# A change to a kernel

A Trainium2 kernel in Tile. Each change is traced through the code before it is run; then its result is given, and at the end why.

## The inputs

From the reference program:

~~~python
D_MODEL = 1024
BATCH = 1
SEQ = 512
DEPTH = 2
HEAD_DIM = 64
EPS = 1e-6
LRU_WIDTH = D_MODEL // 2
LRU_BLOCKS = 8
LRU_BLOCK = LRU_WIDTH // LRU_BLOCKS
LRU_CONV = 4
LRU_C = 8.0
SB_HEADS = 8
SB_WIDTH = SB_HEADS * HEAD_DIM
Q_BLOCK = 128
N_EVEN_SPLITS = 5
SWA_HEADS = D_MODEL // HEAD_DIM
SWA_KV_HEADS = 4
SWA_GROUP = SWA_HEADS // SWA_KV_HEADS
WINDOW = 128
D_FF = 2816
FFN_CONV = 3
N_EVEN = (DEPTH + 1) // 2
N_ODD = DEPTH // 2
kernel_name = "hybrid_rglru_stickbreak_swasink_convffn"
_drawn_inputs = setup_inputs
def setup_inputs(seed: int = 0) -> dict:
    key = jax.random.key(seed)
    ks = iter(jax.random.split(key, 40))
    def nrm(shape, scale):
        return jax.random.normal(next(ks), shape, jnp.float32) * scale
    d = D_MODEL
    u = jax.random.uniform(next(ks), (N_EVEN, LRU_WIDTH), jnp.float32, minval=0.9, maxval=0.999)
    a0 = u ** (1.0 / LRU_C)
    lam = jnp.log(a0) - jnp.log1p(-a0)
    return {
        "x": nrm((BATCH, SEQ, d), 1.0),
        "c": nrm((BATCH, d), 1.0),
        "ada_w": nrm((DEPTH, d, 6 * d), 0.5 * d ** -0.5),
        "ada_b": nrm((DEPTH, 6 * d), 0.02),
        "norm_mix_g": 1.0 + nrm((DEPTH, d), 0.02),
        "norm_ffn_g": 1.0 + nrm((DEPTH, d), 0.02),
        "ev_w_in": nrm((N_EVEN, d, N_EVEN_SPLITS * LRU_WIDTH), d ** -0.5),
        "ev_conv_w": nrm((N_EVEN, LRU_CONV, LRU_WIDTH), LRU_CONV ** -0.5),
        "ev_conv_b": nrm((N_EVEN, LRU_WIDTH), 0.02),
        "ev_wa": nrm((N_EVEN, LRU_BLOCKS, LRU_BLOCK, LRU_BLOCK), LRU_BLOCK ** -0.5),
        "ev_ba": nrm((N_EVEN, LRU_WIDTH), 0.02),
        "ev_wx": nrm((N_EVEN, LRU_BLOCKS, LRU_BLOCK, LRU_BLOCK), LRU_BLOCK ** -0.5),
        "ev_bx": nrm((N_EVEN, LRU_WIDTH), 0.02),
        "ev_lam": lam,
        "ev_qn_g": 1.0 + nrm((N_EVEN, HEAD_DIM), 0.02),
        "ev_kn_g": 1.0 + nrm((N_EVEN, HEAD_DIM), 0.02),
        "ev_w_out": nrm((N_EVEN, LRU_WIDTH + SB_WIDTH, d), (LRU_WIDTH + SB_WIDTH) ** -0.5),
        "od_w_in": nrm((N_ODD, d, (SWA_HEADS + 2 * SWA_KV_HEADS) * HEAD_DIM), d ** -0.5),
        "od_qn_g": 1.0 + nrm((N_ODD, HEAD_DIM), 0.02),
        "od_kn_g": 1.0 + nrm((N_ODD, HEAD_DIM), 0.02),
        "od_sinks": nrm((N_ODD, SWA_HEADS), 1.0),
        "od_w_out": nrm((N_ODD, SWA_HEADS * HEAD_DIM, d), (SWA_HEADS * HEAD_DIM) ** -0.5),
        "ffn_w_gate": nrm((DEPTH, d, D_FF), d ** -0.5),
        "ffn_w_up": nrm((DEPTH, d, D_FF), d ** -0.5),
        "ffn_conv_w": nrm((DEPTH, FFN_CONV, D_FF), FFN_CONV ** -0.5),
        "ffn_conv_b": nrm((DEPTH, D_FF), 0.02),
        "ffn_w_down": nrm((DEPTH, D_FF, d), D_FF ** -0.5),
    }
def setup_inputs(seed=0):
    import zlib
    import numpy as np
    out = dict(_drawn_inputs(seed))
    spreads = {}
    factors = {'norm_mix_g': 8.0,
     'norm_ffn_g': 6.561,
     'ev_conv_b': 3.915,
     'ev_ba': 8.0,
     'ev_bx': 8.0,
     'ev_qn_g': 8.0,
     'ev_kn_g': 8.0,
     'od_qn_g': 8.0,
     'od_kn_g': 8.0,
     'od_sinks': 64.0,
     'ffn_conv_b': 8.0}
    for name, (base, spread) in spreads.items():
        noise = np.random.default_rng([zlib.crc32(name.encode()), seed]).standard_normal(out[name].shape)
        drawn = base * np.exp(spread * noise) if base else spread * noise
        out[name] = __import__('jax').numpy.asarray(drawn.astype(out[name].dtype))
    for name, factor in factors.items():
        out[name] = (out[name] * factor).astype(out[name].dtype)
    return out
~~~

## The kernel

This version passes the check below. Parts that the changes do not touch are left out, as marked.

~~~python
from contextlib import ExitStack
import numpy as np
import concourse.bass as bass
import concourse.tile as tile
from concourse import mybir
from concourse._compat import with_exitstack
F32 = mybir.dt.float32
F32R = mybir.dt.float32r
BF16 = mybir.dt.bfloat16
AF = mybir.ActivationFunctionType
ALU = mybir.AluOpType
P = 128
S = 512
D = 1024
KC = D // P
NB = S // P
DFF = 2816
NFF = DFF // P
PLAIN = (NFF, 4)
PAIRS = [tuple(range(n, NFF, 2)) for n in PLAIN]
NWS = [4 * len(p) + 3 for p in PAIRS]
DOWN_AT = ((9, 17), (10, 18))
EPS = 1e-6
NEG = -1.0e30
_COLS = {}
# ... lines 26 to 32 stand in the diff
    _COLS[_name] = (_n, _w)
    _n += _w
NCOLS = _n
UNITS = {}
_u = 0
for _name, _w in (
    ("l0_qk", 8), ("l0_v", 4), ("l0_xr", 4), ("l0_gr", 4), ("l0_outA", 4), ("l0_outB", 4),
    ("g0", PLAIN[0]), ("u0", PLAIN[0]),
    ("l1_k", 2), ("l1_v", 2), ("l1_q", 8), ("l1_outA", 4), ("l1_outB", 4), ("g1", PLAIN[1]), ("u1", PLAIN[1]),
    ("d0", 16), ("d1", 16),
):
    UNITS[_name] = _u
    _u += _w
NUNITS = _u
# ... lines 47 to 57 stand in the diff
    wpool = ctx.enter_context(tc.tile_pool(name="wpool", bufs=4))
    work = ctx.enter_context(tc.tile_pool(name="work", bufs=2))
    pmm = ctx.enter_context(tc.tile_pool(name="pmm", bufs=4, space=bass.MemoryType.PSUM))
    paux = ctx.enter_context(tc.tile_pool(name="paux", bufs=8 - 4, space=bass.MemoryType.PSUM))
    def mm_bank(name):
        return pmm.tile([P, 512], F32, tag="mm", name=name)
    def aux_bank(name):
        return paux.tile([P, 512], F32, tag="aux", name=name)
    def bank(sel, name):
        return aux_bank(name) if sel else mm_bank(name)
    def raw_tile(name):
        return wpool.tile([P, 1024], F32, tag="raw", name=name, bufs=3)
    def pin(i):
        return tc.keep_in_program_order(i)
    c_s = const.tile([P, D], F32, name="c_s")
    col = const.tile([P, NCOLS], F32, name="col")
    x = const.tile([P, KC, S], F32, name="x")
    hpool = ctx.enter_context(tc.tile_pool(name="hpool", bufs=1))
    def h_tiles(name):
        return [hpool.tile([P, KC, S], F32R, tag=f"h{i}", name=f"{name}_{i}") for i in range(2)]
    hh, hl = h_tiles("h0")
    cs = const.tile([P, 128 + 256 + 66], F32, name="cs")
    csb = const.tile([P, 256], BF16, name="csb")
# ... lines 81 to 85 left out
    ones = const.tile([P, P], F32, name="ones")
    zero = const.tile([P, 1], F32, name="zero")
    epst = const.tile([P, 1], F32, name="epst")
    gg = const.tile([P, 2], F32, name="gg")
    s8 = const.tile([P, 8], F32, name="s8")
    nsink = const.tile([P, 16], F32, name="nsink")
    dummy = const.tile([P, 1], F32, name="dummy")
    nsh = const.tile([P, KC], F32, name="nsh")
    nc.sync.dma_start(c_s, cvec.to_broadcast([P, D]))
    V.memset(ones, 1.0 / D)
    V.memset(zero, 0.0)
    V.memset(epst, EPS)
    def head_sums(st, s, c, i=0, first=True, last=True):
        PE.matmul(st[32 * c:32 * c + 32], eblk[:, 32 - i:64 - i], s, start=first, stop=last,
                  tile_position=(0, 32 * c))
    def head_columns(dst, st, nc_, name):
        n = 32 * nc_
        msb = work.tile([P, S], F32, tag="sd", name=f"msb_{name}", bufs=1)
        V.tensor_copy(msb[:n], st[:n])
        tq = aux_bank(f"tq_{name}")
        for t in range(NB):
            PE.transpose(tq[:, t * P:t * P + n], msb[:n, t * P:(t + 1) * P], ident[:n, :n])
        tv = tq.rearrange("p (t c i) -> p t c i", t=NB, c=4)[:, :, :nc_, :dst.shape[3]]
        A.activation(dst, tv, AF.Sqrt, bias=epst)
        V.reciprocal(dst, dst)
    def head_spread(b, d, c):
        e = work.tile([P, NB, P], F32, tag="sq", name=f"e_{c}")
        ev = e.rearrange("p t (i k) -> p t i k", i=2)
        src = d[:, :, c, 0:2].unsqueeze(3).to_broadcast([P, NB, 2, 64])
        A.activation(ev, src, AF.Copy)
        for t in range(NB):
            PE.matmul(b[:, t * P:(t + 1) * P], e[:, t], ident, start=True, stop=True)
    def C(name, i=0, w=1):
        o, n = _COLS[name]
        assert i + w <= n
        return col[:, o + i:o + i + w]
    def fetch(i):
        raw = raw_tile(f"raw_{i}")
        nc.sync.dma_start(raw, wu[i])
        return raw
    def prep(i, raw=None, pin=lambda i: i, into=None):
        raw = raw or fetch(i)
        if into is None:
            into = [wpool.tile([P, 1024], F32R, tag=t, name=f"{t}_{i}") for t in ("whi", "wlo")]
        hi, lo = into
        pin(A.activation(hi, raw, AF.Copy))
        pin(V.tensor_tensor(out=lo, in0=raw, in1=hi.bitcast(F32), op=ALU.subtract))
# ... lines 133 to 140 left out
    def prefetch(ahead, pin=lambda i: i):
        while pending and len(ready) < ahead:
            key = pending.pop(0)
            ready[key] = prep(key, None, pin)
    def take(key, ahead=3, pin=lambda i: i):
        if key in spare:
            return spare.pop(key)
        prefetch(1, pin)
        r = ready.pop(key)
        prefetch(ahead, pin)
        return r
    def unit(name, i=0):
        return UNITS[name] + i
    def split(dst_hi, dst_lo, src, pin=lambda i: i):
        pin(A.activation(dst_hi, src, AF.Copy))
        pin(V.tensor_tensor(out=dst_lo, in0=src, in1=dst_hi.bitcast(F32), op=ALU.subtract))
    def copy(on_act, dst, src):
        if on_act:
            A.activation(dst, src, AF.Copy)
        else:
            V.tensor_copy(dst, src)
    def mm3(out, whi, wlo, rhi, rlo, first, last):
        PE.matmul(out, whi, rhi, start=first, stop=False)
        PE.matmul(out, whi, rlo, start=False, stop=False)
# ... lines 165 to 171 stand in the diff
        return t
    def ada_col(l, s, m, t):
# ... lines 174 to 189 stand in the diff
        g = C(("nfg" if ffn else "nmg") + str(l), m, w)
        V.scalar_tensor_tensor(
            out=gs[:, 2 * l + ffn, m:m + w], in0=ada_ap(l, 4 if ffn else 1, m, w), scalar=1.0,
            in1=g, op0=ALU.add, op1=ALU.mult)
    class Norm:
        def __init__(self, l, ffn):
            self.l, self.ffn, self.tag = l, ffn, f"{l}_{ffn}"
            self.acc = work.tile([P, S], F32, tag="acc", name=f"acc_{self.tag}", bufs=1)
            self.r = None
            self.place = None
        def square(self, m, sl, pin=lambda i: i):
            if m == 0:
                A.activation(self.acc[:, sl], x[:, 0, sl], AF.Square)
                return
            s = work.tile([P, S], F32, tag="sq", name=f"sq_{self.tag}_{m}_{sl.start}")
            pin(A.activation(s[:, sl], x[:, m, sl], AF.Square))
            V.tensor_tensor(out=self.acc[:, sl], in0=self.acc[:, sl], in1=s[:, sl], op=ALU.add)
        def rstd(self, sl, parts=None, pin=lambda i: i, b=None):
            parts = parts or [self.acc[:, sl]]
            self.b = b or aux_bank(f"ms_{self.tag}_{sl.start}")
            n = 2 * len(parts)
            for i, a_ in enumerate(parts):
                for j in range(2):
                    k = 2 * i + j
                    pin(PE.matmul(self.b[:, j:j + 1], a_[:, j * P:(j + 1) * P], ones[:, 0:1], start=k == 0, stop=k == n - 1))
            self.d = work.tile([P, 2], F32, tag="sd2", name=f"sd_{self.tag}_{sl.start}")
            pin(A.activation(self.d, self.b[:, 0:2], AF.Sqrt, bias=epst))
            pin(V.reciprocal(self.d, self.d))
        def spread(self, pin=lambda i: i):
            for j in range(2):
                pin(PE.matmul(self.b[:, 256 + j * P:256 + (j + 1) * P], self.d[:, j:j + 1].to_broadcast([P, P]), ident,
                              start=True, stop=True))
            return self.b[:, 256:512]
        def keep(self, b, sl, pin=lambda i: i):
            if self.r is None:
                self.r = work.tile([P, S], F32, tag="rstd", name=f"rstd_{self.tag}", bufs=1)
            pin(A.activation(self.r[:, sl], b, AF.Copy))
        def chunk(self, m, sl, r=None, pin=lambda i: i, between=lambda: None, then=lambda w: None):
            l, ffn = self.l, self.ffn
            if self.place is None:
                t = work.tile([P, S], F32, tag="ht", name=f"ht_{self.tag}_{m}_{sl.start}")[:, sl]
            else:
                t = self.place(m, sl)
            pin(V.scalar_tensor_tensor(out=t, in0=x[:, m, sl], scalar=gs[:, 2 * l + ffn, m:m + 1],
                                       in1=self.r[:, sl] if r is None else r, op0=ALU.mult, op1=ALU.mult))
            w = between()
            sh = ada_ap(l, 3 if ffn else 0, m)
            pin(A.activation(hh[:, m, sl], t, AF.Identity, bias=sh))
            then(w)
            pin(V.scalar_tensor_tensor(out=hl[:, m, sl], in0=t, scalar=sh, in1=hh[:, m, sl].bitcast(F32),
                                       op0=ALU.add, op1=ALU.subtract))
            return w
        def half(self, sl, pin=lambda i: i):
            with tc.high_priority():
                b = self.spread(pin)
                for m in range(KC):
                    self.chunk(m, sl, b)
        def start(self, sl, pin=lambda i: i):
            with tc.high_priority():
# ... lines 249 to 251 left out
    def proj(bank, w, sl=FULL):
        for k in range(KC):
            ws = slice(k * P, (k + 1) * P)
            mm3(bank[:, sl], w[0][:, ws], w[1][:, ws], hh[:, k, sl], hl[:, k, sl], k == 0, k == KC - 1)
    def add_x(bank, l, s, m, sl):
        V.scalar_tensor_tensor(out=x[:, m, sl], in0=bank[:, sl], scalar=ada_ap(l, s, m), in1=x[:, m, sl],
                               op0=ALU.mult, op1=ALU.add)
    keep = ctx.enter_context(tc.tile_pool(name="keep", bufs=1))
# ... lines 260 to 262 left out
    pers = lay0.enter_context(tc.tile_pool(name="l0", bufs=1))
    q2 = [pers.tile([P, 4, S], F32R, name=f"q0_{i}") for i in range(2)]
    k2 = [pers.tile([P, 4, S], F32R, name=f"k0_{i}") for i in range(2)]
    kl = [pers.tile([P, 4, S], F32R, name=f"kl0_{i}") for i in range(2)]
    xcs = pers.tile([P, 2, 2, S], F32R, tag="v", name="xcs")
    rkq = pers.tile([P, NB, 4, 4], F32, name="rkq")
    nrq = pers.tile([P, NB, 4, 4], F32, name="nrq")
    first_w = kept("first_w", [P, 2, D], F32)
    first = {}
    def load_first(s, m):
        t = first_w[s][:, m % 2]
        nc.sync.dma_start(t, adaw[0, s * 8 + m])
        first[s, m] = t
    def first_col(s, m):
        return pin(ada_col(0, s, m, first[s, m]))
    qk_raw = {}
    def fetch_qk(m):
        load_first(1, m)
        load_first(0, m)
        qk_raw[m] = fetch(pending.pop(0))
    nc.gpsimd.dma_start(col[:, :64], cols[:, :64])
    nc.gpsimd.dma_start(cs[:, 0:128], cst[:, 0:128])
    for m in range(0, KC, 2):
        nc.sync.dma_start(x[:, m:m + 2], xT[:, m:m + 2])
    fetch_qk(0)
    fetch_qk(1)
    pin(A.activation(c_s, c_s, AF.Silu))
    preload(AF.Sqrt)
    nrm = Norm(0, 0)
    ms = aux_bank("ms0")
    warm = aux_bank("warm")
    def busy(n):
        for _ in range(n):
            pin(PE.matmul(warm[:, :P], ones, ones, start=True, stop=True))
    busy(34)
    with tc.high_priority():
        acc = None
        for m in range(0, KC, 2):
            s = wpool.tile([P, 2, S], F32, tag="whi", name=f"sq0_{m}")
            pin(A.activation(s, x[:, m:m + 2], AF.Square))
            pin(V.tensor_tensor(out=s[:, 0], in0=s[:, 0], in1=s[:, 1], op=ALU.add))
            if m in (2, 4):
                pin(V.tensor_tensor(out=s[:, 0], in0=s[:, 0], in1=acc, op=ALU.add))
            acc = s[:, 0]
            if m >= 4:
                for j in range(NB):
                    pin(PE.matmul(ms[:, j:j + 1], acc[:, j * P:(j + 1) * P], ones[:, 0:1], start=m + j == 4,
                                  stop=m + j == KC - 2 + NB - 1))
                busy(m // 2 - 2)
        sd = work.tile([P, NB], F32, tag="sd2", name="sd0")
        pin(A.activation(sd, ms[:, 0:NB], AF.Sqrt, bias=epst))
        first_col(1, 0)
        make_gs(0, 0, 0, 1)
        pin(V.reciprocal(sd, sd))
        first_col(0, 0)
        rb = aux_bank("rb0")
        for j in range(NB):
            pin(PE.matmul(rb[:, j * P:(j + 1) * P], sd[:, j:j + 1].to_broadcast([P, P]), ident, start=True, stop=True))
        busy(2)
        def first_weights():
            raw = qk_raw.pop(0)
            whi, wlo = (wpool.tile([P, 1024], F32R, tag=n, name=f"{n}_0") for n in ("whi", "wlo"))
            pin(V.tensor_copy(whi, raw))
            return whi, wlo, raw
        whi, wlo, raw = nrm.chunk(0, FULL, rb, pin, first_weights, lambda w:
                                  pin(V.tensor_tensor(out=w[1], in0=w[2], in1=w[0].bitcast(F32), op=ALU.subtract)))
        nrm.keep(rb, FULL, pin)
    def rg_tile(name):
        return pers.tile([P, S], F32, tag="rg", name=name, bufs=8)
    banks = [bank(b >= 4, f"qk{b}") for b in range(8)]
    def qk(m, w):
        for b in range(8):
            ws = slice(b * P, (b + 1) * P)
            mm3(banks[b], w[0][:, ws], w[1][:, ws], hh[:, m], hl[:, m], False, m == KC - 1)
    for a_, b_ in ((whi, hh), (wlo, hh), (whi, hl)):
        for b in range(8):
            PE.matmul(banks[b], a_[:, b * P:(b + 1) * P], b_[:, 0], start=a_ is whi and b_ is hh, stop=False)
    fetch_qk(2)
    for m in range(1, KC):
# ... lines 342 to 344 left out
        w = nrm.chunk(m, FULL, None, pin, lambda: prep(unit("l0_qk", m), qk_raw.pop(m), pin))
        if m == 1:
            nc.sync.dma_start(col[:, 64:], cols[:, 64:])
            nc.sync.dma_start(cs[:, 128:], cst[:, 128:])
            nc.sync.dma_start(csb, cstb)
        if m + 2 < KC:
            fetch_qk(m + 2)
        if m == 4:
            sp = softplus_exp(nc, const, C("lam", 0, 4))
            preload(AF.Sqrt)
        qk(m, w)
    prefetch(2)
    kraw = [rg_tile(f"kraw{c}") for c in range(4)]
    qlo = keep.tile([P, 4, S], F32R, tag="y0", name="qlo")
# ... lines 359 to 363 left out
            s[b] = work.tile([P, S], F32, tag="ht" if b < 4 else "sq", name=f"sqk_{b}", bufs=2)
# ... lines 365 to 378 left out
        pin(V.scalar_tensor_tensor(out=gg[:, l:l + 1], in0=C(f"qg{l}"), scalar=0.125, in1=C(f"kg{l}"),
                                   op0=ALU.mult, op1=ALU.mult))
    head_columns(rkq, st, 4, "0")
    V.tensor_scalar(out=nrq, in0=rkq, scalar1=-1.0, scalar2=None, op0=ALU.mult)
    for c in range(4):
        b = aux_bank(f"rk{c}")
        head_spread(b, rkq, c)
        kn = work.tile([P, S], F32, tag="ht", name=f"kn_{c}")
        V.scalar_tensor_tensor(out=kn, in0=kraw[c], scalar=gg[:, 0:1], in1=b, op0=ALU.mult, op1=ALU.mult)
# ... lines 388 to 392 left out
    ada_step(ADA_STEPS[0])
    yh, yl = kept("y", [P, 4, S])
    for pair in ((0, 1), (2, 3)):
        r, ig, a, xc, bg, ge = {}, {}, {}, {}, {}, {}
        for c in pair:
            bx = mm_bank(f"xr{c}")
            proj(bx, take(unit("l0_xr", c)))
            ada_step(ADA_STEPS[1])
            xc[c] = rg_tile(f"xc{c}")
            A.activation(xc[c], bx, AF.Identity, bias=C("cb", c), scale=C("cw", 12 + c))
            for s in (1, 2, 3):
                V.scalar_tensor_tensor(out=xc[c][:, s:], in0=bx[:, :S - s], scalar=C("cw", (3 - s) * 4 + c),
                                       in1=xc[c][:, s:], op0=ALU.mult, op1=ALU.add)
        for c in pair:
# ... lines 407 to 409 left out
            nc.sync.dma_start(graw[:, :256], gate[c])
            gw = work.tile([P, 2, 256], F32R, tag="sq", name=f"gw{c}")
            gwh, gwl = gw[:, 0], gw[:, 1]
            split(gwh, gwl, graw[:, :256])
            pr, pi = aux_bank(f"pr{c}"), aux_bank(f"pi{c}")
# ... lines 415 to 418 left out
            pin(A.activation(r[c], pr, AF.Sigmoid, bias=C("ba", c)))
            pin(A.activation(ig[c], pi, AF.Sigmoid, bias=C("bx", c)))
            V.tensor_tensor(out=ig[c], in0=ig[c], in1=xc[c], op=ALU.mult)
        for c in pair:
            bg[c] = mm_bank(f"gr{c}")
            proj(bg[c], take(unit("l0_gr", c)))
            ada_step(ADA_STEPS[2])
# ... lines 426 to 429 left out
        for c in pair:
            a2 = rg_tile(f"a2{c}")
            A.activation(a2, a[c], AF.Square)
            V.scalar_tensor_tensor(out=r[c], in0=a2, scalar=1.0, in1=r[c], op0=ALU.add, op1=ALU.mult)
# ... lines 434 to 436 left out
        for c in pair:
            pin(A.activation(r[c], r[c], AF.Sqrt))
            V.tensor_tensor(out=ig[c], in0=ig[c], in1=r[c], op=ALU.mult)
            V.tensor_tensor_scan(out=a[c], data0=a[c], data1=ig[c], initial=0.0, op0=ALU.mult, op1=ALU.add)
            V.tensor_tensor(out=ge[c], in0=a[c], in1=ge[c], op=ALU.mult)
            split(yh[:, c], yl[:, c], ge[c])
    vb = [mm_bank(f"v{t}") for t in range(NB)]
    for u in range(4):
        w = take(unit("l0_v", u))
        for kk in range(2):
            k = 2 * u + kk
            sl = slice(kk * 512, (kk + 1) * 512)
            for t in range(NB):
                ts = slice(t * P, (t + 1) * P)
                mm3(vb[t], hh[:, k, ts], hl[:, k, ts], w[0][:, sl], w[1][:, sl], k == 0, k == KC - 1)
        ada_step(ADA_STEPS[3])
    wts = [hpool.tile([P, KC * S], F32, tag=f"h{i}", name=f"wt_{i}") for i in range(2)]
    slots = [wts[0][:, o:o + 1280] for o in (0, 1280, 2560)] + [wts[1][:, 2048 + o:2048 + o + 1280] for o in (0,)]
# ... lines 455 to 457 left out
    for t in range(NB):
        A.activation(v[:, t], vb[t], AF.Copy)
# ... lines 460 to 467 left out
    def att_z(h):
# ... lines 469 to 471 left out
        for i in range(NB):
# ... lines 473 to 475 left out
            PE.matmul(z[:, :n], q2[h % 2][:, c, qs], k2[h % 2][:, c, :n], start=True, stop=False)
            PE.matmul(z[:, :n], q2[h % 2][:, c, qs], kl[h % 2][:, c, :n], start=False, stop=False)
            PE.matmul(z[:, n - P:n], identb, maskb, start=False, stop=True)
# ... lines 479 to 481 left out
            V.tensor_tensor_scan(out=w[i][:, ::-1], data0=sm[:, 0:n][:, ::-1], data1=w[i][:, ::-1],
                                 initial=0.0, op0=ALU.mult, op1=ALU.add)
        state["w", h] = w
    def att_t(h):
        w = state.pop(("w", h))
        wt = slots[h % 4]
        for ji, js in enumerate(((0,), (1, 3), (2,))):
# ... lines 489 to 491 left out
            for j in js:
                for i in range(j, NB):
                    PE.transpose(tb[:, o:o + P], w[i][:, j * P:(j + 1) * P], ident)
# ... lines 495 to 497 left out
    def att_o(c):
        wt = [state.pop(("t", 2 * c + i)) for i in range(2)]
        av = mm_bank(f"av{c}")
        for j in range(NB):
            n = S - j * P
            ws = slice(toff[j], toff[j] + n)
            for i in range(2):
                h = 2 * c + i
                PE.matmul(av[i * 64:i * 64 + 64, j * P:S], v[:, j, h * 64:(h + 1) * 64], wt[i][:, ws],
                          start=j == 0, stop=j == NB - 1, tile_position=(0, i * 64))
        split(q2[0][:, c], q2[1][:, c], av)
    def out_m(w, l, m, srch, srcl, sl=FULL, mid=None):
        b = aux_bank(f"o{l}_{m}_{sl.start}")
        for k in range(4):
            ws = slice((m % 2) * 512 + k * P, (m % 2) * 512 + (k + 1) * P)
            i = mm3(b[:, sl], w[0][:, ws], w[1][:, ws], srch[:, k, sl], srcl[:, k, sl], k == 0, k == 3)
# ... lines 514 to 522 left out
    def tail(nrm, run, ms, before=lambda: None):
# ... lines 524 to 535 left out
        nrm.start(HALVES[0], pin)
        for m in ms[:cut]:
            nrm.square(m, HALVES[1], pin)
        for m in ms[cut:]:
            run(m, HALVES[1], spread if m == ms[-1] else None)
            nrm.square(m, HALVES[1], pin)
    def out_tail(l, srch, srcl, tiles, place=None):
        nrm = Norm(l, 1)
        nrm.place = place
        for u in range(2):
            if u == 1:
                prep_spare([unit(f"{n}{l}", 1) for n in ("g", "u")], tiles)
            out_unit(take(unit(f"l{l}_outB", u)), l, u, srch, srcl, FULL, nrm)
# ... lines 549 to 558 stand in the diff
            att_t(s_ - at)
        if s_ < 8:
            att_z(s_)
        if s_ == 1:
            v_steps()
# ... lines 564 to 572 stand in the diff
            ws = slice(k * P, (k + 1) * P)
            for b, w in pairs:
                mm3(b[:, sl], w[0][:, ws], w[1][:, ws], hh[:, k, sl], hl[:, k, sl], k == 0, k == KC - 1)
    def ffn(l, nrm, nxt=None, before=None, after=None, b11=None, b21=None):
        LO, HI = HALVES
        steps = PAIRS[l]
        NST, PL = len(steps), PLAIN[l]
        with tc.tile_pool(name=f"ffn{l}", bufs=2) as pool:
            G, ah, al = nc.gpsimd, {}, {}
            def act_tiles(name, shape=(P, S), dtype=F32R):
                return [pool.tile(list(shape), dtype, tag=t, name=f"{t}{name}", bufs=8 if NST else 9) for t in ("ah", "al")]
            def finish(f, bg, bu, sign):
                t = pool.tile([P, S], F32, tag="gt", name=f"gt{l}_{f}")
                A.activation(t, bg, AF.Identity, bias=C(f"fb{l}", f), scale=C(f"fw{l}", 44 + f))
                for s in (1, 2):
                    V.scalar_tensor_tensor(out=t[:, s:], in0=bg[:, :S - s], scalar=C(f"fw{l}", (2 - s) * 22 + f),
                                           in1=t[:, s:], op0=ALU.mult, op1=ALU.add)
                A.activation(t, t, AF.Silu)
                def close():
                    V.scalar_tensor_tensor(out=t, in0=bu, scalar=sign, in1=t, op0=ALU.mult, op1=ALU.mult)
# ... lines 593 to 604 left out
            rings = {"raw": (3, []), "a12": (1, []), "sw": (4, []), "adaw": (2, []), "w": (4, [])}
            class Item:
# ... lines 607 to 617 left out
                def tile(self):
                    assert self.room(), self.name
                    rings[self.tag][1].append(self)
                    bufs = rings[self.tag][0]
                    p = wpool if self.tag in ("raw", "adaw") else pool
                    self.t = p.tile([P, 1024], F32, tag=self.tag, name=f"r_{self.name}", bufs=bufs)
# ... lines 624 to 629 left out
                def sum(self):
# ... lines 631 to 634 left out
                    if self.plus is not None:
                        G.dma_start(self.t, self.plus, accum_op=ALU.add)
                    elif self.base is not None:
# ... lines 638 to 640 left out
                        G.tensor_tensor(out=self.t, in0=self.base[0].t, in1=self.base[1].t, op=ALU.add)
                        for b in self.base:
                            b.left -= 1
                def prep(self, pin=lambda i: i):
# ... lines 645 to 647 left out
                    rings["w"][1].append(Held(self))
                    n = self.width
                    hi, lo = (wpool.tile([P, 1024], F32R, tag=t, name=f"{t}_{self.name}") for t in ("whi", "wlo"))
# ... lines 651 to 659 left out
            for i in range(NST):
                b = [ws[l * NWS[0] + 4 * i + j] for j in range(4)]
# ... lines 662 to 664 left out
                s2 = Item(f"s2_{l}_{i}", None, "adaw", base=(s1, a11))
                s4 = Item(f"s4_{l}_{i}", None, "adaw", base=(s2, a12))
                blocks.append({"A": a11, "B": s3, "C": s4, "D": a22, "E": a12, "F": s1, "G": s2})
            def pair_of(t):
                return [t[:, i] for i in range(2)]
            if NST:
                n1 = pair_of(pool.tile([P, 2, 4, 256], F32R, tag="n1", name=f"n1_{l}", bufs=1))
            ks = [slice(0, 4), slice(4, 8)]
            p11, p21, p22, t4 = ([h[:, ks[k], sl] for h in (hh, hl)] for k, sl in ((0, LO), (1, LO), (1, HI), (0, HI)))
            def add_to(a, b):
                for i in range(2):
                    G.dma_start(a[i], b[i], accum_op=ALU.add)
            def split_form(dst, src, neg=False):
                for i in range(2):
                    hi, lo = (d[:, 2 * i:2 * i + 2] for d in dst)
                    pin(A.activation(hi, src[i], AF.Copy, scale=-1.0 if neg else 1.0))
                    if neg:
                        pin(V.scalar_tensor_tensor(out=lo, in0=src[i], scalar=-1.0, in1=hi.bitcast(F32),
                                                   op0=ALU.mult, op1=ALU.subtract))
# ... lines 684 to 688 left out
            def product(i, slot):
                w, b = blocks[i][slot].w, forms[slot]
                for j in range(2):
                    s = st[i].setdefault(j, {})
                    if slot == "A":
                        s["y"] = aux_bank(f"y{l}_{i}_{j}")
# ... lines 695 to 697 left out
                    for k in range(4):
                        o = j * 512 + k * P
                        m = [PE.matmul(out, w[a][:, o:o + P], b[c][:, k], start=slot in "AEF" and k + a + c == 0,
# ... lines 701 to 706 left out
                    if slot == "A":
                        s["p1"] = work.tile([P, S], F32, tag="sq", name=f"p1_{l}_{i}_{j}")
                        A.activation(s["p1"][:, LO], y[:, LO], AF.Copy)
                    elif slot == "F":
                        s["p5"] = work.tile([P, S], F32, tag="ht", name=f"p5_{l}_{i}_{j}")
                        A.activation(s["p5"][:, LO], x[:, HI], AF.Copy)
                        V.tensor_tensor(out=x[:, LO], in0=x[:, LO], in1=s["p1"][:, LO], op=ALU.add)
                    elif slot == "G":
                        V.tensor_tensor(out=x[:, HI], in0=y[:, LO], in1=s["p5"][:, LO], op=ALU.add)
                    elif slot == "B":
                        V.tensor_tensor(out=y[:, HI], in0=y[:, LO], in1=s["p5"][:, LO], op=ALU.add)
                    elif slot == "C":
                        s["close"] = finish(steps[i] + j, x, y, -1.0)
                    elif slot == "D":
                        s["close"]()
            def out_x(b, m, sl):
                add_x(b, l, 5, m, sl)
                if nxt is None:
                    nc.sync.dma_start(outT[:, m, sl], x[:, m, sl])
# ... lines 726 to 757 left out
            def job(it, run, us, done=True):
# ... lines 759 to 761 left out
                order.append((it, run, done))
            def slot(i, n):
                job(blocks[i][n], lambda w: product(i, n), 2.8)
            def plain(f):
                b = {}
                def run(n, w):
                    b[n] = bank(n == "u", f"{n}{l}_{f}")
                    proj(b[n], w)
                    if n == "u":
                        finish(f, b["g"], b["u"], 1.0)()
                        if l == 0:
                            ada_step(3)
                for n in ("g", "u"):
                    job(Item(f"{n}{l}_{f}", wu[UNITS[f"{n}{l}"] + f], "raw"), lambda w, n=n: run(n, w), 5.5)
            def downs(gi):
                for m in range(KC):
                    job(Item(f"d{l}_{gi}_{m}", wu[UNITS[f"d{l}"] + 8 * gi + m], "raw"),
                        lambda w, m=m: down(gi, m, w), 5.5)
            tails = [Item(f"dt{l}_{i}", ws[l * NWS[0] + 4 * NST + i], "raw") for i in range(3)]
# ... lines 781 to 797 left out
            if NST:
                slot(NST - 1, "C")
                slot(NST - 1, "D")
            job(tails[1], lambda w: (down_part(2, w), down_part(3, w)), 5.5)
            job(tails[2], down_rest, 5.5)
            last = [Item(f"d{l}_2_{m}", w6[l * 4 + m - 4], "raw", 768) for m in range(4, KC)]
            for m in range(4, KC if nxt is None else KC - 2):
                sls = HALVES if m == KC - 1 else (FULL,)
                job(last[m - 4], lambda w, m=m, sls=sls: down_last(m, w, sls), 4.1)
            seen = []
            for it, _, _ in order:
                if it not in seen:
                    seen.append(it)
# ... lines 811 to 813 left out
            def loads(c):
                now, full = order[c][0].at, set()
                for it in list(to_load):
                    if it.at - it.lead > now:
                        break
                    if it.t is None and (it.tag in full or not it.room()):
                        full.add(it.tag)
# ... lines 821 to 851 left out
            if NST:
                n2, t3 = (pair_of(t) for t in kept(f"forms{l}", [P, 2, 4, 256]))
                forms = {"A": p11, "B": t3, "C": p22, "D": t4, "E": p21, "F": n1, "G": n2}
                f11, f21 = twos(b11), twos(b21)
                def shift(t, ms, sign):
                    for i, m in enumerate(ms):
                        pin(A.activation(t[i // 2][:, i % 2], t[i // 2][:, i % 2], AF.Identity,
                                         bias=ada_ap(l, 3, m) if sign > 0 else nsh[:, m:m + 1], scale=sign))
# ... lines 860 to 864 left out
                def make_n2():
                    for a, b in zip(f11, b22):
                        pin(V.tensor_tensor(out=a, in0=a, in1=b, op=ALU.add))
# ... lines 868 to 877 left out
            for f in range(2):
                finish(f, early[2 * f], early[2 * f + 1], 1.0)()
                if l == 0:
                    ada_step(3)
            for c, (it, run, done) in enumerate(order):
                loads(c)
                sums(c)
                preps(c)
                it.prep()
                run(it.w)
                if done:
                    it.held.left = 0
                if c in todo:
                    todo[c]()
                if l == 0 and c == 4:
                    ada_need(0, 5)
            if nxt is None:
                return None
            pending.extend(unit_order(1))
# ... lines 897 to 903 stand in the diff
    def before_l1():
        ada_need(1, 1)
        ada_need(1, 0)
        make_gs(1, 0)
    def kv_start():
        kb = [mm_bank(f"k1_{c}") for c in range(2)]
        vb = [bank(t >= 2, f"v1_{t}") for t in range(NB)]
        kw = [take(unit("l1_k", c), 1, pin) for c in range(2)]
        vw = [take(unit("l1_v", u)) for u in range(2)]
        for sl in HALVES:
            if sl is HALVES[1]:
                nrm1.start(sl)
                nrm1.half(sl)
                prefetch(2)
            proj2(list(zip(kb, kw)), sl)
            for t in (0, 1) if sl is HALVES[0] else (2, 3):
                ts = slice(t * P, (t + 1) * P)
                for k in range(KC):
                    w, ws = vw[k // 4], slice(k % 4 * 256, (k % 4 + 1) * 256)
                    mm3(vb[t][:, :256], hh[:, k, ts], hl[:, k, ts], w[0][:, ws], w[1][:, ws], k == 0, k == KC - 1)
# ... lines 924 to 928 left out
    fx = ctx.enter_context(tc.tile_pool(name="fx", bufs=1))
    b11, b21 = (fx.tile([P, 4, 256], F32, name=n) for n in ("b11", "b21"))
    lay1 = ExitStack()
    pl = lay1.enter_context(tc.tile_pool(name="l1", bufs=1))
    q2 = [pl.tile([P, KC, S], F32R, name=f"q1_{i}") for i in range(2)]
    oh, ol = q2
    kh, kl = kept("k1", [P, 4, S])
# ... lines 936 to 938 left out
    kraw = pl.tile([P, 2, S], F32, tag="sc", name="kraw1", bufs=3)
    st = aux_bank("stk1")
    s = [work.tile([P, S], F32, tag="sq", name=f"sqk1_{c}", bufs=2) for c in range(2)]
# ... lines 942 to 944 left out
    for c in range(2):
        head_sums(st, s[c], c)
    head_columns(rk, st, 2, "k1")
    V.tensor_scalar(out=nsink, in0=C("sinks", 0, 16), scalar1=-1.0, scalar2=None, op0=ALU.mult)
    for t in range(NB):
        V.tensor_copy(v1[:, t], vb[t][:, :256])
    for c in range(2):
        b = aux_bank(f"rk1_{c}")
        head_spread(b, rk, c)
        kn = work.tile([P, S], F32, tag="ht", name=f"kn1_{c}")
        V.scalar_tensor_tensor(out=kn, in0=kraw[:, c], scalar=gg[:, 1:2], in1=b, op0=ALU.mult, op1=ALU.mult)
# ... lines 956 to 962 left out
    def swa_s(kv, n):
# ... lines 964 to 967 left out
        sb = [aux_bank(f"s{kv}_{n}_{i}") for i in range(2)]
        def sv(g):
            return sb[g % 2][:, (g // 2) * 256:(g // 2) * 256 + nk]
        for g in range(4):
            q = q2[g % 2][:, 2 * kv + g // 2, qs]
            PE.matmul(sv(g), q, kh[:, kv, k0:k0 + nk], start=True, stop=False)
            PE.matmul(sv(g), q, kl[:, kv, k0:k0 + nk], start=False, stop=True)
        sc = pl.tile([P, 4, 257], F32, tag="sc", name=f"sc{kv}_{n}", bufs=3)
        m8 = pl.tile([P, 12], F32, tag="m8", name=f"m8{kv}_{n}", bufs=3)
        ks = slice(256 - nk, 256)
        nc.gpsimd.tensor_copy(sc[:, :, 256:257], nsink[:, 4 * kv:4 * kv + 4].unsqueeze(2))
        for g in range(4):
            h = 4 * kv + g
            V.tensor_tensor_reduce(
                out=sc[:, g, ks], in0=sv(g), in1=mask1[:, ks], scale=nrq[h // 8][:, n, h // 2 % 4, h % 2:h % 2 + 1],
                scalar=nsink[:, h:h + 1], op0=ALU.add, op1=ALU.min, accum_out=m8[:, g:g + 1])
# ... lines 984 to 987 left out
        for g in range(2):
            V.tensor_scalar(out=sc[:, g, ks], in0=sc[:, g, ks], scalar1=m8[:, 8 + g:9 + g], scalar2=None, op0=ALU.mult)
        nc.gpsimd.tensor_tensor(out=sc[:, 2:4, ks], in0=sc[:, 2:4, ks],
                                in1=m8[:, 10:12].unsqueeze(2).to_broadcast([P, 2, nk]), op=ALU.mult)
        state["s", kv, n] = sc
    def swa_t(kv, n):
        sc = state.pop(("s", kv, n))
        nkb = 1 if n == 0 else 2
        pt = [pl.tile([P, S], F32, tag="pt", name=f"pt{kv}_{n}_{i}", bufs=8) for i in range(nkb)]
        for kb_ in range(nkb):
            tb = mm_bank(f"pt{kv}_{n}_{kb_}")
            o = 256 - (nkb - kb_) * P
            for g in range(4):
                PE.transpose(tb[:, g * P:(g + 1) * P], sc[:, g, o:o + P], ident)
            copy((1, 0)[kb_], pt[kb_], tb)
        state["p", kv, n] = pt
    def swa_o(pair, n):
        pt = [state.pop(("p", 2 * pair + i, n)) for i in range(2)]
        nkb = 1 if n == 0 else 2
        qs = slice(n * P, (n + 1) * P)
        ov = mm_bank(f"ov{pair}_{n}")
        for kb_ in range(nkb):
            t = n - nkb + 1 + kb_
            for i in range(2):
                vs = slice((2 * pair + i) * 64, (2 * pair + i) * 64 + 64)
                PE.matmul(ov[i * 64:i * 64 + 64], v1[:, t, vs], pt[i][kb_], start=kb_ == 0, stop=kb_ == nkb - 1,
                          tile_position=(0, i * 64))
        cs_ = slice(4 * pair, 4 * pair + 4)
        split(oh[:, cs_, qs], ol[:, cs_, qs], ov.rearrange("p (g q) -> p g q", g=4))
    stq = {}
    def q_proj(c):
        half, cc = c // 4, c % 4
        if cc == 0:
# ... lines 1021 to 1038 stand in the diff
    for c in range(4):
        q_proj(c)
    ada_need(1, 2)
    steps = [(2 * pair + i, n) for pair in range(2) for n in range(NB) for i in range(2)]
    DT, DO = 2, 3
    for i in range(16 + DO):
        if i > DO and (i - DO) % 2:
            swa_o(steps[i - DO][0] // 2, steps[i - DO][1])
        if DT <= i < 16 + DT:
            swa_t(*steps[i - DT])
        if i < 16:
            swa_s(*steps[i])
        if i in L1_Q_STEPS:
# ... lines 1052 to 1055 left out
    ada_need(1, 3)
    ada_need(1, 4)
    make_gs(1, 1)
    V.tensor_scalar(out=nsh, in0=ada_ap(1, 3, 0, KC), scalar1=-1.0, scalar2=None, op0=ALU.mult)
# ... lines 1060 to 1077 left out
def softplus_exp(nc, pool, lam):
    V, A = nc.vector, nc.scalar
    t = pool.tile([P, 5, 4], F32, name="sp_t")
    m, e, d = (t[:, i] for i in range(3))
    V.tensor_scalar(out=m, in0=lam, scalar1=-1.0, scalar2=0.0, op0=ALU.mult, op1=ALU.max)
    V.tensor_scalar(out=d, in0=lam, scalar1=0.0, scalar2=2.0, op0=ALU.min, op1=ALU.mult)
    V.tensor_tensor(out=d, in0=d, in1=lam, op=ALU.subtract)
    A.activation(e, d, AF.Exp)
    return t
def softplus8(nc, t, out):
    V = nc.vector
    m, z, d, z2, s = (t[:, i] for i in range(5))
    V.tensor_scalar(out=d, in0=z, scalar1=2.0, scalar2=None, op0=ALU.add)
    V.reciprocal(d, d)
    V.tensor_tensor(out=z, in0=z, in1=d, op=ALU.mult)
    V.tensor_tensor(out=z2, in0=z, in1=z, op=ALU.mult)
    V.tensor_scalar(out=s, in0=z2, scalar1=1.0 / 17.0, scalar2=None, op0=ALU.mult)
    for k in (15, 13, 11, 9, 7, 5, 3):
        V.scalar_tensor_tensor(out=s, in0=s, scalar=1.0 / k, in1=z2, op0=ALU.add, op1=ALU.mult)
    V.scalar_tensor_tensor(out=s, in0=s, scalar=1.0, in1=z, op0=ALU.add, op1=ALU.mult)
    V.scalar_tensor_tensor(out=s, in0=s, scalar=2.0, in1=m, op0=ALU.mult, op1=ALU.add)
    V.tensor_scalar(out=out[:, 0:4], in0=s, scalar1=8.0, scalar2=None, op0=ALU.mult)
    V.tensor_scalar(out=out[:, 4:8], in0=s, scalar1=-8.0, scalar2=None, op0=ALU.mult)
def _layout(i):
    f = {k: np.asarray(v) for k, v in i.items()}
# ... lines 1103 to 1109 stand in the diff
        "qg1": np.tile(f["od_qn_g"][0], 2)[:, None], "kg1": np.tile(f["od_kn_g"][0], 2)[:, None],
        "sinks": np.broadcast_to(f["od_sinks"][0][None, :], (P, 16)),
    }
    for l in range(2):
        parts[f"ada_b{l}"] = colmat(f["ada_b"][l])
        parts[f"nmg{l}"] = colmat(f["norm_mix_g"][l])
        parts[f"nfg{l}"] = colmat(f["norm_ffn_g"][l])
        parts[f"fw{l}"] = colmat(f["ffn_conv_w"][l].reshape(-1))
        parts[f"fb{l}"] = colmat(f["ffn_conv_b"][l])
# ... lines 1119 to 1124 stand in the diff
    def pairs(w):
        b = mblocks(w)
        return b.reshape(b.shape[0] // 2, 2, P, -1).transpose(0, 2, 1, 3).reshape(b.shape[0] // 2, P, -1)
    def kmajor(w, per):
        k, n = w.shape
        return w.reshape(k // P // per, per, P, n).transpose(0, 2, 1, 3).reshape(k // P // per, P, per * n)
    ev = f["ev_w_in"][0]
    od = f["od_w_in"][0]
    gate = np.zeros((4, P, 2, P), np.float32)
    for q, n in ((0, "ev_wa"), (1, "ev_wx")):
        for b in range(8):
            o = (b % 2) * 64
            gate[b // 2, o:o + 64, q, o:o + 64] = f[n][0, b]
# ... lines 1138 to 1143 left out
    ws, w6 = [], []
    rows = f["od_w_out"][0].reshape(2, 2, 4, 64, D).transpose(0, 2, 1, 3, 4).reshape(D, D)
    u["l1_outA"], u["l1_outB"] = pairs(rows[0:512]), pairs(rows[512:1024])
    for l in range(2):
# ... lines 1148 to 1150 left out
        for i in PAIRS[l]:
            for m in (g, up):
                b = m[i:i + 2].reshape(2, P, 2, 512).transpose(2, 1, 0, 3).reshape(2, P, 1024)
                ws += [b[0:1], b[1:2]]
        u[f"d{l}"] = np.concatenate([mblocks(wd[:8 * P]), mblocks(wd[8 * P:16 * P])])
        b = mblocks(wd[16 * P:])
        for m in (0, 2):
            ws.append(np.concatenate([b[m, :, :512], b[m + 1, :, :512]], axis=1)[None])
        ws.append(np.concatenate([b[m, :, 512:] for m in range(4)], axis=1)[None])
        w6.append(b[4:])
    wu = np.concatenate([u[n] for n in UNITS], axis=0)
    assert wu.shape == (NUNITS, P, 1024)
    ws, w6 = np.concatenate(ws, axis=0), np.concatenate(w6, axis=0)
    import ml_dtypes
    i_ = np.arange(P)
    cst = np.zeros((P, 450), np.float32)
    cst[:, 0:128] = np.eye(P)
    cst[0:64, 128 + 32] = 1.0 / 64
    cst[64:128, 128 + 33] = 1.0 / 64
# ... lines 1170 to 1176 stand in the diff
    nc = _bacc.Bacc("TRN2", target_bir_lowering=False, num_devices=1, dynamic_dma_scratch_size=4096)
    arrays, args = {}, []
    for name, a in _layout(inputs).items():
        a = np.ascontiguousarray(a)
        arrays[name] = a
        args.append(nc.dram_tensor(name, a.shape, mybir.dt.from_np(a.dtype), kind="ExternalInput").ap())
    args.append(nc.dram_tensor("outT", (P, KC, S), F32, kind="ExternalOutput").ap())
    with tile.TileContext(nc) as tc:
        trunk(tc, *args)
    r = _run(nc, [arrays], core_ids=[0])
    o = np.asarray(r.results[0]["outT"])
    return np.ascontiguousarray(o.transpose(2, 1, 0).reshape(1, S, D))
~~~

## The check

Each version is built for the chip and then run in the instruction-level simulator with its race detector on. The run must end, and the outputs must be finite and agree with the reference within bounds. A version can fail by a data race, a semaphore race, a deadlock, NaN or inf, wrong values, a read of memory that it has not written, or a refusal by the build. The simulator fills memory that was never written with NaN and refuses most reads of bytes that still belong to an earlier tile. Tile gives a tile its slot at its first write; tiles of one tag take their slots in the order in which the code first writes them, while other ready work may be reordered; a deadlock over slots is found when the kernel is built. The race detector takes semaphore waits and drains, with what follows from them, as order. Queue order serves between TensorE's matmuls and transposes, except in the row-tile case below; on another engine it does not order a compute instruction's write after an earlier compute instruction's read, whatever the distance. It also counts as data races, when nothing orders them, two engines on one PSUM bank and 32-partition quadrant, reads included; two matmuls from different row tiles of one tiling mode into one bank and quadrant; and two Pool instructions in which different Q7 cores both read or both write the same 16 partitions, the cores being counted from each operand's start partition. A wait on an engine's compute instruction covers its earlier compute instructions. Most reads of SBUF or PSUM bytes last written under another tensor's name are refused, padding included.

## Change 1, to the kernel above

~~~diff
--- before.py
+++ after.py
@@ -26,7 +26,7 @@
 _n = 0
 for _name, _w in (
     ("ada_b0", 48), ("nmg0", 8), ("pad", 8), ("ada_b1", 48), ("nmg1", 8), ("nfg0", 8), ("nfg1", 8),
-    ("lam", 4), ("cw", 16), ("cb", 4), ("ba", 4), ("bx", 4),
+    ("lam", 4), ("c", 8), ("cw", 16), ("cb", 4), ("ba", 4), ("bx", 4),
     ("qg0", 1), ("kg0", 1), ("qg1", 1), ("kg1", 1),
     ("fw0", 66), ("fw1", 66), ("fb0", 22), ("fb1", 22), ("sinks", 16),
 ):
@@ -47,11 +47,11 @@
 L0_OUT_STEPS = (5, 6, 8, 9)
 L1_Q_STEPS = (1, 3, 5, 7)
 L1_OUT_STEPS = (11, 13, 15, 17)
-ADA_STEPS = (0, 1, 2, 1, 1)
+ADA_STEPS = (0, 1, 1, 1)
 FULL = slice(0, S)
 HALVES = (slice(0, S // 2), slice(S // 2, S))
 @with_exitstack
-def trunk(ctx, tc, xT, cvec, cols, adaw, wu, ws, w6, gate, cst, cstb, outT):
+def trunk(ctx, tc, xT, cvec, cols, adaw, adap, wu, ws, w6, gate, cst, cstb, outT):
     nc = tc.nc
     V, A, PE = nc.vector, nc.scalar, nc.tensor
     const = ctx.enter_context(tc.tile_pool(name="const", bufs=1))
@@ -165,7 +165,8 @@
         return PE.matmul(out, wlo, rhi, start=False, stop=last)
     ada = const.tile([P, 2, 48], F32, name="ada")
     gs = const.tile([P, 4, KC], F32, name="gs")
-    ada_q = [(l, s, m) for l in range(2) for s in (1, 0, 2, 4, 3, 5) for m in range(8)][16:]
+    ada_q = [(l, s, m) for l in range(2) for s in ((2, 5), (1, 0, 2, 4, 3, 5))[l] for m in range(8)]
+    ada_fly = []
     def ada_load(l, s, m):
         t = wpool.tile([P, 1024], F32, tag="adaw", name=f"adaw_{l}_{s}_{m}", bufs=2)
         nc.sync.dma_start(t, adaw[l, s * 8 + m])
@@ -174,16 +175,49 @@
         return V.tensor_tensor_reduce(
             out=t, in0=t, in1=c_s, scale=1.0, scalar=C(f"ada_b{l}", s * 8 + m),
             op0=ALU.mult, op1=ALU.add, accum_out=ada[:, l, s * 8 + m:s * 8 + m + 1])
+    def ada_land():
+        q, t = ada_fly.pop(0)
+        with tc.high_priority(offset=-100):
+            pin(ada_col(*q, t))
     def ada_step(n=1):
         for _ in range(n):
             if ada_q:
+                if len(ada_fly) == 2:
+                    ada_land()
                 q = ada_q.pop(0)
-                t = ada_load(*q)
-                with tc.high_priority(offset=-100):
-                    pin(ada_col(*q, t))
+                ada_fly.append((q, ada_load(*q)))
     def ada_need(l, s):
         while any(q[0] == l and q[1] == s for q in ada_q):
             ada_step()
+        while any(q[0] == l and q[1] == s for q, _ in ada_fly):
+            ada_land()
+    cmat = const.tile([P, KC, 32], F32, name="cmat")
+    ada_pe = [(s, h, j) for s in (4, 3) for h in range(2) for j in range(4)]
+    ada_pe_fly, ada_pe_bank = [], {}
+    def ada_pe_step(n=2):
+        for (s, h, j), t in ada_pe_fly:
+            if j == 0:
+                ada_pe_bank[0] = aux_bank(f"adab_{s}_{h}")
+            b = ada_pe_bank[0]
+            for i in range(2):
+                q = 2 * j + i
+                g = 32 * (q % 4)
+                PE.matmul(b[g:g + 32], cmat[:, q], t[:, i * 512:(i + 1) * 512], start=q < 4, stop=q >= 4,
+                          tile_position=(0, g))
+            if j == 3:
+                sb = work.tile([P, S], F32, tag="sd", name=f"adas_{s}_{h}", bufs=1)
+                A.activation(sb, b, AF.Copy)
+                for i in range(4):
+                    PE.matmul(b[:, i:i + 1], sb[:, i * P:(i + 1) * P], ones[:, 0:1], start=True, stop=True)
+                V.scalar_tensor_tensor(out=ada_ap(0, s, 4 * h, 4), in0=b[:, 0:4], scalar=float(D),
+                                       in1=C("ada_b0", s * 8 + 4 * h, 4), op0=ALU.mult, op1=ALU.add)
+        ada_pe_fly.clear()
+        for _ in range(n):
+            if ada_pe:
+                s, h, j = ada_pe.pop(0)
+                t = wpool.tile([P, 1024], F32, tag="adaw", name=f"adap_{s}_{h}_{j}", bufs=2)
+                nc.sync.dma_start(t, adap[(s - 3) * 8 + h * 4 + j])
+                ada_pe_fly.append(((s, h, j), t))
     def ada_ap(l, s, m, w=1):
         return ada[:, l, s * 8 + m:s * 8 + m + w]
     def make_gs(l, ffn, m=0, w=KC):
@@ -549,10 +583,11 @@
         ws = [take(unit(f"l{l}_outB", u), 1 if u < 3 else 2) for u in (2, 3)]
         tail(nrm, lambda m, sl, mid=None: out_m(ws[m // 2 - 2], l, m, srch, srcl, sl, mid), (4, 5, 6, 7))
         return nrm
+    ada_need(0, 2)
+    V.memset(cmat, 0.0)
+    A.activation(cmat[:, :, 0], C("c", 0, 8), AF.Silu)
     at, ao = 2, 3
     for s_ in range(8 + ao):
-        if s_ == 2:
-            ada_need(0, 2)
         if s_ > ao and (s_ - ao) % 2:
             att_o((s_ - ao) // 2)
         if at <= s_ < 8 + at:
@@ -564,9 +599,7 @@
         if s_ in L0_OUT_STEPS:
             u = L0_OUT_STEPS.index(s_)
             out_unit(take(unit("l0_outA", u)), 0, u, yh, yl)
-        ada_step(ADA_STEPS[4])
-    ada_need(0, 3)
-    ada_need(0, 4)
+        ada_pe_step()
     make_gs(0, 1)
     def proj2(pairs, sl):
         for k in range(KC):
@@ -897,7 +930,7 @@
             prep_spare([unit("l1_v", u) for u in range(2)], kept("spare1", [P, 2, 1024]))
             for it in last[2:]:
                 it.prep()
-            prefetch(1)
+            prefetch(2)
             tail(nxt, lambda m, sl, mid=None: down_last(m, last[m - 4].w, (sl,), mid), (KC - 2, KC - 1), before)
             return after()
     nrm1 = Norm(1, 0)
@@ -1021,18 +1054,16 @@
             stq[0] = aux_bank(f"stq1_{half}")
         b = mm_bank(f"q1_{c}")
         proj(b, take(unit("l1_q", c)))
-        s = work.tile([P, S], F32, tag="sq", name=f"sqq1_{c}", bufs=2)
+        s = work.tile([P, S], F32, tag="sq" if cc < 2 else "ht", name=f"sqq1_{c}", bufs=2)
         A.activation(s, b, AF.Square)
         for i in range(2):
             rows, other = slice(i * 64, i * 64 + 64), slice(64 - i * 64, 128 - i * 64)
             split(q2[i][rows, c], q2[i][other, c], b[rows])
-        if c % 2 == 0:
-            stq[1] = s
-            return
-        head_sums(stq[0], stq[1], cc - 1)
-        head_sums(stq[0], s, cc)
+        stq[1 + cc] = s
         if cc < 3:
             return
+        for i in range(4):
+            head_sums(stq[0], stq[1 + i], i)
         hs = nrq[half]
         head_columns(hs, stq[0], 4, f"q1_{half}")
         V.tensor_scalar(out=hs, in0=hs, scalar1=-1.0, scalar2=None, op0=ALU.mult)
@@ -1103,7 +1134,7 @@
     def colmat(v):
         return np.ascontiguousarray(v.reshape(-1, P).T)
     parts = {
-        "pad": np.zeros((P, 8), np.float32),
+        "pad": np.zeros((P, 8), np.float32), "c": colmat(f["c"][0]),
         "cw": colmat(f["ev_conv_w"][0].reshape(-1)), "cb": colmat(f["ev_conv_b"][0]),
         "ba": colmat(f["ev_ba"][0]), "bx": colmat(f["ev_bx"][0]), "lam": colmat(f["ev_lam"][0]),
         "qg0": np.tile(f["ev_qn_g"][0], 2)[:, None], "kg0": np.tile(f["ev_kn_g"][0], 2)[:, None],
@@ -1119,6 +1150,7 @@
     cols = np.concatenate([parts[n] for n in _COLS], axis=1).astype(np.float32)
     xT = np.ascontiguousarray(f["x"][0].T.reshape(KC, P, S).transpose(1, 0, 2))
     adaw = np.ascontiguousarray(f["ada_w"].transpose(0, 2, 1).reshape(2, 48, P, D))
+    adap = np.ascontiguousarray(f["ada_w"][0][:, 3 * D:5 * D].reshape(4, 2, P, 4, 512).transpose(3, 0, 2, 1, 4).reshape(16, P, 1024))
     def mblocks(w):
         k, n = w.shape
         return w.reshape(k // P, P, n // P, P).transpose(2, 1, 0, 3).reshape(n // P, P, k)
@@ -1170,7 +1202,7 @@
     cst[:, 194:322] = np.where(i_[None, :] > i_[:, None], 0.0, NEG)
     cst[:, 322:450] = np.where(i_[None, :] <= i_[:, None], 0.0, NEG)
     cstb = np.concatenate([np.eye(P), np.where(i_[None, :] < i_[:, None], 0.0, NEG)], axis=1).astype(ml_dtypes.bfloat16)
-    return {"xT": xT, "cvec": f["c"].reshape(1, D), "cols": cols, "adaw": adaw, "wu": wu, "ws": ws, "w6": w6, "gate": gate.reshape(4, P, 256), "cst": cst, "cstb": cstb}
+    return {"xT": xT, "cvec": f["c"].reshape(1, D), "cols": cols, "adaw": adaw, "adap": adap, "wu": wu, "ws": ws, "w6": w6, "gate": gate.reshape(4, P, 256), "cst": cst, "cstb": cstb}
 def kernel(**inputs):
     import concourse.bacc as _bacc
     from concourse.bass_utils import run_bass_kernel_spmd as _run
~~~

### Trace

1. The hunks in order.
- `_COLS` gains `("c", 8)` after `lam`, and later columns move by 8.
- `ADA_STEPS` becomes `(0, 1, 1, 1)`, and `trunk` takes `adap`.
- `ada_q` drops layer 0 parts 4 and 3. `ada_fly` now holds loaded `adaw` tiles whose `ada_col` has not been written yet.
- New `cmat` [128, 8, 32]. `ada_pe_step` uses tag `adaw` (bufs=2), an aux bank, work tag `sd`, and tiled matmuls.
- The attention loop is preceded by `ada_need(0, 2)`, the memset and a Silu. `ada_pe_step()` replaces the fifth step, and two `ada_need` calls go.
- `prefetch(1)` becomes `prefetch(2)`.
- `q_proj` keeps four squares, two in `sq` and two in `ht`.
- The host adds `c` and `adap`.

2. Columns. `c` starts beyond column 64: 48+8+8+48+8+8+8+4 = 140. `nc.sync.dma_start(col[:, 64:], cols[:, 64:])` writes it before the Silu. The first DMA still covers `ada_b0`, `nmg0` and `pad`. `parts` is concatenated in the order of `_COLS`, and `colmat` gives [p, q] = c[128q+p]. This closes.

3. Layout of `adap`. Rows reshape to (j, i, p) with k = (2j+i)·128+p, and columns to four groups of 512 numbered 2(s-3)+h. After `transpose(3, 0, 2, 1, 4)`, the index is group·4+j = (s-3)·8+4h+j, exactly the one loaded. For s=4, h=1, j=3 it is 15, the last of 16. In `t`, the columns `i*512` hold row block q=2j+i, matching `cmat[:, q]`. This closes.

4. Arithmetic of the PE path. Are the accumulation groups sound? Trip j=0 writes quadrants 0 and 32 for q=0,1, and j=1 writes 64 and 96, each with start. Trips j=2,3 (q=4..7) add to the same quadrants with stop. The Trainium skill's PSUM page confines a first matmul's clear to the bank and the quadrants that it writes, so no group loses its bits. All four tiles use 128 rows and differ by column, so no pair comes from different row tiles. Columns 1 to 31 of `cmat` are zero by `V.memset(cmat, 0.0)`, and column 0 comes from Silu. `sb` is therefore all written and finite. Summing over partitions with `ones` = 1/1024 and scaling by `float(D)` gives the dot product, and bias columns s·8+4h.. match. The four one-column outputs are separate groups with nothing to accumulate. PE overwrites `b` only after ACT's read, a dependency Tile tracks. The Vector op has one PSUM tensor input, which is legal.

5. Count of PE steps. The loop runs 11 trips with two items each. Trip 0 loads items 0,1. Trip 8 computes items 14,15, the last. Parts 4 and 3 are complete before `make_gs(0, 1)`. This closes by value.

6. The vector-side queue up to attention. Printed calls: `ADA_STEPS[0]` gives 0. `[1]` runs for four c, `[2]` for four c, and `[3]` for four u, each giving 1. Total 12.
Step 1: fly = {(0,2,0)}. Step 2: two in fly. Step 3 lands (0,2,0), then loads (0,2,2). Step 12 lands (0,2,7)+2 = (0,5,1), then loads (0,5,3).
Indices 0..7 are part 2, and 8..11 are (0,5,0..3). Thus 10 have landed and fly = {(0,5,2), (0,5,3)}.

7. Does `ada_need(0, 2)` empty fly? Its first loop finds no (0,2,·) in `ada_q`. Its second tests `q[0] == l and q[1] == s for q, _ in ada_fly`, and both entries are part 5. It lands nothing. Both `adaw` slots hold tiles whose reader `ada_col` is not yet in the code.

8. Next `adaw` tile. `ada_pe_step()` in trip 0 does `t = wpool.tile([P, 1024], F32, tag="adaw", ..., bufs=2)` and a DMA into it. Tile frees a slot after all accessors of the old tile, so adap_4_0_0 waits for `ada_col(0,5,2)`. Where is that? `ada_land` is reached only by a later `ada_step` or `ada_need`. The first printed ones come in `ffn`, after `finish(f, early[2 * f], early[2 * f + 1], 1.0)()`.

9. Could the scheduler simply bring that `ada_col` forward? It needs only its DMA, `c_s` and `col`, so as free work it could. But `pin(ada_col(*q, t))` is `tc.keep_in_program_order`, and here it must stay behind Vector work written before it. Is any of that dependent on adap_4_0_0?
- `tail` calls `nrm.start(HALVES[0], pin)`, and `rstd` has `pin(V.reciprocal(self.d, self.d))`, reading what came from `aux_bank(f"ms_...")`.
- Tiles of tag `aux` are first written in code order. `adab_4_0` precedes that bank, and its first write is the matmul reading adap_4_0_0.
- Independently, `hh` of the early projections needs `gs` and `ada_ap(0, 3)`, both from the adap tiles.
The body of `start` is left out, but it receives `pin` and no other printed place gives the half its root.

10. The cycle: DMA of adap_4_0_0 waits for a slot, freed by `ada_col(0,5,2)`. That op stays behind the Norm(0,1) reciprocal, which waits for an aux bank ordered after `adab_4_0`, which waits for the DMA. The old code wrote each `ada_col` directly after its load, so no slot was held across other work. Hidden extra `ada_step` calls would still leave two entries in fly; they would not clear it.

11. End of the queue. Layer 0's 22 plain blocks give 66 steps, and 12+66 = 78 exceeds 64 items. When `ada_q` is empty, `if ada_q` is false and `ada_step` lands nothing. So (1,5,6) and (1,5,7) stay in fly until some `ada_need(1, 5)`, and no printed line calls it. `add_x` reads part 5 for m = 6, 7. If no left-out line calls it, this is a read of unwritten bytes in `ada`. It lies behind the cycle.

12. `q_proj`. Squares for cc 0,1 take both `sq` slots and cc 2,3 both `ht` slots, then `head_sums` reads all four before `head_columns`. The next half's squares follow these readers. `stq[1+cc]` covers keys 1 to 4, and `stq[1 + i]` matches. This closes. `prefetch(2)` makes one more weight pair with bufs=4; left-out lines decide who else holds `whi`, so no fault is drawn from it.

13. Weighing. The layout, arithmetic and PSUM groups hold. The slot cycle of steps 7 to 10 is met at build time on any schedule that respects the pins, ahead of the possible unwritten read of step 11. The remaining doubt is how strictly the pin binds. The forecast is a deadlock over the two `adaw` slots.

Verdict before the run: it deadlocks (chance of passing: 9 in 100).

### Result

The version deadlocked.

~~~text
DeadlockException: Deadlock detected!
Tile adap_4_0_0_1274 (needed by I-1275, InstDMACopy from kernel.py::219) is waiting for a slot of tag 'adaw' of pool 'wpool' (bufs=2); all of that tag's slots are held by adaw_0_5_2_1191, adaw_0_5_3_1224.
Tile raw_27_1934 (needed by I-1935, InstDMACopy from kernel.py::124) is waiting for a slot of tag 'raw' of pool 'wpool' (bufs=3); all of that tag's slots are held by raw_24_1685, raw_25_1821, raw_26_1882.
Tile whi_24_1687 (needed by I-1689, InstActivation from kernel.py::131) is waiting for a slot of tag 'whi' of pool 'wpool' (bufs=4); all of that tag's slots are held by whi_20_1129, whi_21_1162, whi_22_1195, whi_23_1582.
If the tiles on a line above must be live at the same time, raise bufs= for their tag or give some of them another tag.
  line 1216, in kernel: with tile.TileContext(nc) as tc:
~~~

## Trying a fix

Steps 6 to 10 found it: adap_4_0_0 waits because adaw_0_5_2 and adaw_0_5_3 hold both slots. The raw_27 and whi_24 lines likely follow from it. Every load in flight must land before attention; ada_step must also land the last pair, which step 11 leaves unread.

~~~diff
--- before.py
+++ after.py
@@ -182,7 +182,7 @@
     def ada_step(n=1):
         for _ in range(n):
+            if len(ada_fly) == 2 or (ada_fly and not ada_q):
+                ada_land()
             if ada_q:
-                if len(ada_fly) == 2:
-                    ada_land()
                 q = ada_q.pop(0)
                 ada_fly.append((q, ada_load(*q)))
@@ -585,4 +585,6 @@
         return nrm
     ada_need(0, 2)
+    while ada_fly:
+        ada_land()
     V.memset(cmat, 0.0)
     A.activation(cmat[:, :, 0], C("c", 0, 8), AF.Silu)
~~~

Both old tiles get their pinned readers before the first adap tile, and those readers need nothing from it. After attention 52 items remain; 54 steps load and land them all, against 66 likely in the first ffn, so layer 1's adaw ring starts free. The remaining risks are the left-out holders of aux, whi and raw tiles, whose waits the first deadlock could hide. These seem moderate. Chance of passing: 82 in 100.

The patched version passed the check.

The pass confirms that landing both old tiles before the adap loads removes the deadlock; the patched version was not run on a chip. It cures the fault and gives up only the chance for those two loads to stay in flight into the attention loop. The same drain at the head of `ada_pe_step` should serve too, but it was not run. The condition in `ada_step` was not run alone, so its need is not proven. The forecast's "likely" rests on left-out lines.

## Why change 1 failed

The deciding rule is in the message: a new tile of a tag waits while all the tag's slots are held. Before the change, `ada_step` wrote `ada_col` directly after its `ada_load`, so each slot's reader stood in the code before the next load of the tag. The message names neither the pin nor the `aux` link that steps 9 and 10 use to keep the readers from coming first.

On a chip. The build stops while the instructions are being ordered, so no program exists and nothing reaches a chip.

The trace in hindsight. Steps 6 to 8 decided it, and they hold: twelve calls, ten landings, two leftovers, and no landing from `ada_need(0, 2)`. The result settles the doubt of step 13 whether the build would still find an order, but it does not show which pinned instruction closes the cycle; step 9 rested there on the partly left-out body of `start`. Step 11's possible second fault, the `ada` columns for (1,5,6) and (1,5,7) never written, was not reached in the failing run and was never run alone. The counts empty the queue if all 22 plain blocks of layer 0 are run, which rests on partly left-out calls, and no printed line calls `ada_need(1, 5)`. The patched version does not have it, since `ada_step` now also lands a tile when `ada_q` is empty.

To carry over. When a change defers a tile's reader behind a software queue, count what the queue still holds wherever another user of the same tag begins and wherever the source list runs empty. Where the next user needs the slots, check that a drain filtered by key really lands the tiles that hold them.
